# A change to a kernel

A Trainium2 kernel in Tile. Each change is traced through the code before it is run; then its result is given, and at the end why.

## The inputs

From the reference program:

~~~python
D_MODEL = 1024
BATCH = 1
SEQ = 512
DEPTH = 2
GRID_W = 64
CTX_LEN = 256
N_MIXERS = 2
EXPAND = 2
E_WIDTH = EXPAND * D_MODEL
HEAD_K = 128
N_HEADS = E_WIDTH // HEAD_K
HEAD_V = E_WIDTH // N_HEADS
CHUNK = 16
CONV_W = 31
EPS = 1e-6
kernel_name = "hgrn2_conformer_hybrid_dit"
_first_inputs = setup_inputs
_narrow_inputs = setup_inputs
_drawn_inputs = setup_inputs
def setup_inputs(seed: int = 0) -> dict:
    key = jax.random.key(seed)
    ks = jax.random.split(key, 20)
    n_a = (DEPTH + 1) // 2
    n_b = DEPTH // 2
    f32 = jnp.float32
    def w(k, shape, fan_in):
        return jax.random.normal(k, shape, f32) * fan_in ** -0.5
    def small(k, shape, s=0.02):
        return jax.random.normal(k, shape, f32) * s
    return {
        "x": jax.random.normal(ks[0], (BATCH, SEQ, D_MODEL), f32),
        "c": jax.random.normal(ks[1], (BATCH, D_MODEL), f32),
        "ctx": jax.random.normal(ks[2], (BATCH, CTX_LEN, D_MODEL), f32),
        "c_ctx": jax.random.normal(ks[3], (D_MODEL,), f32),
        "norm_g": 1.0 + small(ks[4], (DEPTH, D_MODEL)),
        "ada_w": w(ks[5], (DEPTH, D_MODEL, 3 * D_MODEL), D_MODEL),
        "ada_b": small(ks[6], (DEPTH, 3 * D_MODEL)),
        "hgrn_w_in": w(ks[7], (n_a, D_MODEL, 5 * E_WIDTH), D_MODEL),
        "hgrn_lb_logits": small(ks[8], (2, n_a, E_WIDTH), 0.1),
        "hgrn_norm_g": 1.0 + small(ks[9], (n_a, HEAD_V)),
        "hgrn_w_out": w(ks[10], (n_a, E_WIDTH, D_MODEL), E_WIDTH),
        "conv_w_in": w(ks[11], (n_b, D_MODEL, 3 * E_WIDTH), D_MODEL),
        "conv_b_in": small(ks[12], (n_b, 3 * E_WIDTH)),
        "conv_dw": w(ks[13], (n_b, CONV_W, E_WIDTH), CONV_W),
        "conv_dw_b": small(ks[14], (n_b, E_WIDTH)),
        "conv_ln_g": 1.0 + small(ks[15], (n_b, E_WIDTH)),
        "conv_ln_b": small(ks[16], (n_b, E_WIDTH)),
        "conv_w_out": w(ks[17], (n_b, E_WIDTH, D_MODEL), E_WIDTH),
        "conv_b_out": small(ks[18], (n_b, D_MODEL)),
        "final_norm_g": 1.0 + small(ks[19], (D_MODEL,)),
    }
def setup_inputs(seed=0):
    import zlib
    import numpy as np
    out = dict(_first_inputs(seed))
    spreads = {}
    factors = {}
    for name, (base, spread) in spreads.items():
        noise = np.random.default_rng([zlib.crc32(name.encode()), seed]).standard_normal(out[name].shape)
        drawn = base * np.exp(spread * noise) if base else spread * noise
        out[name] = __import__('jax').numpy.asarray(drawn.astype(out[name].dtype))
    for name, factor in factors.items():
        out[name] = (out[name] * factor).astype(out[name].dtype)
    return out
def setup_inputs(seed=0):
    out = dict(_narrow_inputs(seed))
    wider = {'ctx': 8.81,
     'c_ctx': 9.73,
     'norm_g': 5.02,
     'hgrn_norm_g': 6.29,
     'conv_b_in': 10.69,
     'conv_dw_b': 8.26,
     'conv_ln_g': 9.41,
     'conv_ln_b': 11.87,
     'conv_b_out': 6.23,
     'final_norm_g': 3.16}
    for name, times in wider.items():
        mean = out[name].mean()
        out[name] = (mean + times * (out[name] - mean)).astype(out[name].dtype)
    return out
def setup_inputs(seed=0):
    import zlib
    import numpy as np
    out = dict(_drawn_inputs(seed))
    spreads = {}
    factors = {}
    for name, (base, spread) in spreads.items():
        noise = np.random.default_rng([zlib.crc32(name.encode()), seed]).standard_normal(out[name].shape)
        drawn = base * np.exp(spread * noise) if base else spread * noise
        out[name] = __import__('jax').numpy.asarray(drawn.astype(out[name].dtype))
    for name, factor in factors.items():
        out[name] = (out[name] * factor).astype(out[name].dtype)
    return out
~~~

## The kernel

This version passes the check below. Parts that the changes do not touch are left out, as marked.

~~~python
from contextlib import ExitStack, nullcontext
import numpy as np
import concourse.bass as bass
import concourse.tile as tile
from concourse import mybir
from concourse._compat import with_exitstack
F32 = mybir.dt.float32
F32R = mybir.dt.float32r
U8 = mybir.dt.uint8
AF = mybir.ActivationFunctionType
ALU = mybir.AluOpType
PSUM = bass.MemoryType.PSUM
P = 128
D = 1024
KD = D // P
L = 512
LC = 256
LT = L + LC
E2 = 2048
NH = 16
NB = L // P
CH = 16
NCH = L // CH
EPS = 1e-6
GRID = 64
ROWS = L // GRID
TAPS = 31
NDFT = 79
NR = 1 + 3 * ((NDFT - 1) // 2)
EMAX = 2.0 ** 60
ZMIN = -41.0
EARLY, EARLY_LOADS, CTX_AT = 5, (3, 2, 0, 0), 2
RX_BUFS, RX_ENG, WE_ENG = 3, (0, 0, 1, 0, 0, 1, 0, 0), (0, 0, 0, 0, 0)
ORDER = (("sums", 0, ()), ("turn", 0, ()), ("pe", 0, (0, 1)), ("sums", 1, ()), ("pe", 0, (2,)), ("turn", 1, ()), ("pe", 0, (3, 4)),
         ("sums", 2, ()), ("pe", 1, (0,)), ("turn", 2, ()), ("pe", 1, (1, 2, 3)), ("sums", 3, ()), ("pe", 1, (4,)), ("rc", 0, ()),
         ("turn", 3, ()), ("pe", 2, (0, 1, 2, 3, 4)), ("ctx", 0, (0, 1, 2, 3, 4, 5, 6, 7)), ("pe", 3, (0, 1, 2, 3, 4)))
LAST_KQ = 1
ADA_RUN = 5
WARM = 8
FINAL = ((0, 2, 0), (2, 4, 0), (4, 6, 0))
SET_LN_EXP, SET_SILU = 6, 18
OUT_SETS = {2: (0, 1, 2, 3), 3: (4, 5), 5: (6, 7, 8, 9)}
C_RESET = 0
C_PRE = C_RESET + L
C_SUF = C_PRE + 256
C_IDN = C_SUF + 256
C_MASK = C_IDN + P
C_FWD = C_MASK + 5 * P
C_INV = C_FWD + P
C_TAP = C_INV + GRID
C_SEL = C_TAP + P
C_END = C_SEL + 2
def cut(ap, offset, dims):
    return bass.AP(tensor=ap.tensor, offset=ap.offset + offset, ap=[ap.ap[0]] + [list(d) for d in dims])
@with_exitstack
def hybrid_kernel(ctx: ExitStack, tc: tile.TileContext, xT, ctxT, cvec, consts, norm_g, ada_b, ada_a, ada_c,
# ... lines 57 to 60 left out
    V = nc.vector
    G = nc.gpsimd
    def load_table(index):
        return nc.scalar.add_instruction(mybir.InstLoadActFuncSet(name=f"I-{nc.next_id()}", act_func_set_id=index, ins=[], outs=[],
                                                                  engine=mybir.EngineType.Activation))
    load_table(SET_LN_EXP)
    cpool = ctx.enter_context(tc.tile_pool(name="cpool", bufs=1))
    wpool = ctx.enter_context(tc.tile_pool(name="wpool", bufs=3))
    hp = ctx.enter_context(tc.tile_pool(name="hp", bufs=1))
    l0 = ExitStack()
    ps_p = l0.enter_context(tc.tile_pool(name="ps_p", bufs=3, space=PSUM))
    ps_s = l0.enter_context(tc.tile_pool(name="ps_s", bufs=2, space=PSUM))
    ps_o = l0.enter_context(tc.tile_pool(name="ps_o", bufs=1, space=PSUM))
    ps_m = l0.enter_context(tc.tile_pool(name="ps_m", bufs=2, space=PSUM))
    p0 = l0.enter_context(tc.tile_pool(name="p0", bufs=1))
    x_sb = cpool.tile([P, KD, L], F32, name="x_sb")
    h_hi = cpool.tile([P, KD, L], F32R, name="h_hi")
    h_lo = cpool.tile([P, KD, L], F32R, name="h_lo")
    cv = cpool.tile([P, KD, 2], F32, name="cv")
    def load(dst, src):
        tc.keep_in_program_order(nc.sync.dma_start(out=dst, in_=src))
    load(cv, cvec)
    kc = p0.tile([P, C_MASK], F32, name="kc")
# ... lines 84 to 87 left out
    ng = cpool.tile([P, 2, KD], F32, name="ng")
    nc.gpsimd.dma_start(out=ng, in_=norm_g)
    ab = cpool.tile([P, 2, 24], F32, name="ab")
    nc.gpsimd.dma_start(out=ab, in_=ada_b)
    hng = cpool.tile([P, 1], F32, name="hng")
    lbl = cpool.tile([P, 2, NH], F32, name="lbl")
    ccols = cpool.tile([P, 5, NH], F32, name="ccols")
    outb = cpool.tile([P, 2, KD], F32, name="outb")
    ones = cpool.tile([P, P], F32, name="ones")
    V.memset(ones, 1.0)
    eps = cpool.tile([P, 1], F32, name="eps")
    V.memset(eps, EPS)
    ones_r = cpool.tile([P, P], F32R, name="ones_r")
    V.tensor_copy(out=ones_r, in_=ones)
    def sigmoid_of_exp(t, pool_min=True):
        (G if pool_min else V).tensor_scalar(out=t, in0=t, scalar1=EMAX, scalar2=None, op0=ALU.min)
        act(out=t, in_=t, func=AF.Ln, bias=1.0)
        act(out=t, in_=t, func=AF.Exp, scale=-1.0)
    sc = cpool.tile([P, KD, 2], F32, name="sc")
    act(out=sc, in_=cv, func=AF.Exp, scale=-1.0)
    sigmoid_of_exp(sc, False)
    V.tensor_tensor(out=sc, in0=sc, in1=cv, op=ALU.mult)
    mod_s = cpool.tile([P, KD, 2], F32, name="mod_s")
    mod_g = cpool.tile([P, KD, 2], F32, name="mod_g")
    ab1 = cpool.tile([P, KD], F32, name="ab1")
    V.tensor_scalar(out=ab1, in0=ab[:, 0, KD:2 * KD], scalar1=1.0, scalar2=None, op0=ALU.add)
    def split(pool, raw, shape, name, lo_eng, tags, bufs, hi_eng=None):
        hi = pool.tile([P] + shape, F32R, name=f"{name}_hi", tag=tags[0], bufs=bufs)
        if hi_eng:
            hi_eng.tensor_copy(out=hi, in_=raw)
        else:
            act(out=hi, in_=raw, func=AF.Copy)
        lo = pool.tile([P] + shape, F32R, name=f"{name}_lo", tag=tags[1], bufs=bufs)
        lo_eng.tensor_tensor(out=lo, in0=raw, in1=hi.bitcast(F32), op=ALU.subtract)
        return hi, lo
    def ada_sums(jj, raws, pool, scz, behind):
        ps = ps_m.tile([P, 512], F32, name=f"adaps{jj}", tag="ms")
        with behind():
            for kk, raw in enumerate(raws):
                for k in range(2):
                    c = (2 * kk + k) % 4
                    end = mm(ps[32 * c:32 * (c + 1)], lhsT=scz[:, 2 * kk + k, :], rhs=raw[:, k, :], start=(kk < 2), stop=(kk >= 2))
        row = pool.tile([P, 512], F32, name=f"adarow{jj}", tag="adarow", bufs=2)
        V.tensor_copy(out=row, in_=ps)
        return row, end
    def ada_turn(jj, row, sel, adat, behind):
        pt_ = cut(adat, 8 * jj, [[1, 8]])
        with behind():
            for i in range(4):
                end = mm(pt_[:, 2 * i:2 * i + 2], lhsT=row[:, i * P:(i + 1) * P], rhs=sel, start=True, stop=True)
        for i in range(2):
            j = 2 * jj + i
            V.tensor_scalar(out=mod_s[:, j, :], in0=pt_[:, 2 * i:2 * i + 2], scalar1=ab[:, 0, j:j + 1], scalar2=None, op0=ALU.add)
            V.tensor_scalar(out=mod_g[:, j, :], in0=pt_[:, 4 + 2 * i:6 + 2 * i], scalar1=ab1[:, j:j + 1],
                            scalar2=ng[:, 0, j:j + 1], op0=ALU.add, op1=ALU.mult)
        return end
    adac = cpool.tile([P, 32], F32, name="adac")
    def ada_pieces(cols, psp=ps_m):
        accs = []
        for col in cols:
            raw = wpool.tile([P, KD, P], F32, name=f"adb{col}", tag="raw")
            nc.sync.dma_start(out=raw, in_=ada_c[col])
            acc = wpool.tile([P, P], F32, name=f"adacc{col}", tag="adacc", bufs=ADA_RUN)
            V.tensor_scalar(out=acc, in0=raw[:, 0, :], scalar1=sc[:, 0, 0:1], scalar2=None, op0=ALU.mult)
            for k in range(1, KD):
                V.scalar_tensor_tensor(out=acc, in0=raw[:, k, :], scalar=sc[:, k, 0:1], in1=acc, op0=ALU.mult, op1=ALU.add)
            accs.append(acc)
        if not accs:
            return
        n, col = len(accs), cols[0]
        ps = psp.tile([P, 512], F32, name=f"adbps{col}", tag="ms")
        last = mm(ps[:, n - 1:n], lhsT=accs[-1], rhs=ones[:, 0:1], start=True, stop=True)
        with tc.issue_after(last.ins):
            for i in range(n - 1):
                mm(ps[:, i:i + 1], lhsT=accs[i], rhs=ones[:, 0:1], start=True, stop=True)
        lay, c0 = (0, 16 + col) if col < 8 else (1, col - 8)
        V.tensor_tensor(out=adac[:, col:col + n], in0=ps[:, 0:n], in1=ab[:, lay, c0:c0 + n], op=ALU.add)
    def rms_rstd(src, T, pool, psp, name, engs, behind=nullcontext):
        acc = {}
        for k in range(KD):
            e = engs[k]
            sq = pool.tile([P, T], F32, name=f"{name}_sq{k}", tag=f"sq{T}" if e in acc else f"acc{e}{T}", bufs=RX_BUFS if e in acc else 1)
# ... lines 170 to 175 left out
        ps = psp.tile([P, 512], F32, name=f"{name}_ss", tag="ms")
        for i, t in enumerate(acc):
            with behind():
                mm(ps[:, :T], lhsT=ones, rhs=t, start=(i == 0), stop=(i == len(acc) - 1))
        act(out=acc[0], in_=ps[:, :T], func=AF.Ln, scale=1.0 / D, bias=eps)
        act(out=acc[0], in_=acc[0], func=AF.Exp, scale=-0.5)
        return acc[0]
    def modulate_with(t, src, k, gcol, scol, r, hi, lo):
        V.scalar_tensor_tensor(out=t, in0=src, scalar=gcol, in1=r, op0=ALU.mult, op1=ALU.mult)
        act(out=hi[k], in_=t, func=AF.Identity, bias=scol)
        V.scalar_tensor_tensor(out=lo[k], in0=t, scalar=scol, in1=hi[k].bitcast(F32), op0=ALU.add, op1=ALU.subtract)
    def modulate(t, k, gcol, scol, hi, lo):
        act(out=hi[k], in_=t, func=AF.Identity, scale=gcol, bias=scol)
        V.tensor_scalar(out=t, in0=t, scalar1=gcol, scalar2=scol, op0=ALU.mult, op1=ALU.add)
        V.tensor_tensor(out=lo[k], in0=t, in1=hi[k].bitcast(F32), op=ALU.subtract)
    def wpiece(src, shape, name, lo_eng, hi_eng=None):
        raw = wpool.tile([P] + shape, F32, name=f"{name}_raw", tag="raw")
        nc.sync.dma_start(out=raw, in_=src)
        return split(wpool, raw, shape, name, lo_eng, ("whi", "wlo"), 3, hi_eng)
    with l0:
        hc_t = [hp.tile([P, KD // 2, LC], F32R, name=f"hc{i}", tag=f"hc{i}") for i in range(4)]
        hc_hi, hc_lo = ([hc_t[i + k // 4][:, k % 4, :] for k in range(KD)] for i in (0, 2))
        hx_hi, hx_lo = ([t[:, k, :] for k in range(KD)] for t in (h_hi, h_lo))
        masks = p0.tile([P, 5, P], U8, name="masks")
        a1s = [p0.tile([P, L], F32, name=f"a1_{i}") for i in range(2)]
        a2s = [p0.tile([P, L], F32, name=f"a2_{i}") for i in range(1)]
        for t in a1s + a2s:
            V.memset(t, 0.0)
        with tc.tile_pool(name="pinit", bufs=1) as pi:
            mk = pi.tile([P, 5, P], F32, name="mk")
            sel = pi.tile([P, 2], F32, name="sel")
            nc.gpsimd.dma_start(out=sel, in_=consts[:, C_SEL:C_END])
            scz = pi.tile([P, KD, 32], F32, name="scz")
            V.memset(scz, 0.0)
            V.tensor_copy(out=scz[:, :, 0:2], in_=sc)
            wsrc = [w_in[2, 0, 0], w_in[3, 0, 0], w_in[2, 0, 1], w_in[0, 0, 0], w_in[0, 0, 1]]
            araws, wraws, todo = [], [], list(range(EARLY))
            for jj in range(4):
                araws.append([pi.tile([P, 2, 512], F32, name=f"ada{jj}_{kk}", tag="araw", bufs=8) for kk in range(4)])
                if jj == 0:
                    for i in range(4):
                        load(x_sb[:, 2 * i:2 * i + 2, :], xT[:, 2 * i:2 * i + 2, :])
                for kk in range(4):
                    load(araws[jj][kk], ada_a[jj, kk])
                for i in todo[:EARLY_LOADS[jj]]:
                    wraws.append(wpool.tile([P, KD, P], F32, name=f"we{i}_raw", tag="raw"))
                    load(wraws[i], wsrc[i])
                todo = todo[EARLY_LOADS[jj]:]
                if jj == CTX_AT:
                    c_sb = pi.tile([P, KD, LC], F32, name="c_sb")
# ... lines 226 to 228 left out
            load(mk, consts[:, C_MASK:C_FWD].rearrange("p (a b) -> p a b", a=5))
            early, end = [], None
            adat = ps_o.tile([P, 512], F32, name="adat", tag="o")
            for i in range(WARM):
                mm(adat, lhsT=ones, rhs=a2s[0], start=True, stop=True)
            def behind():
                return tc.issue_after(end.ins) if end else nullcontext()
            def early_weight():
                i = len(early)
                pool, tags, bufs = (wpool, ("whi", "wlo"), 3) if i < 3 else (pi, ("ehi", "elo"), EARLY - 3)
                w = split(pool, wraws[i], [KD, P], f"we{i}", (V, G)[WE_ENG[i]], tags, bufs)
                pspool, tag = (ps_p, "pj") if i < 3 else (ps_s, "sc")
                early.append((w, pspool.tile([P, 512], F32, name=f"pe{i}", tag=tag)))
            def early_products(jj, which):
                got = None
                for i in which:
                    (hi, lo), ps = early[i]
                    with behind():
                        for k in (2 * jj, 2 * jj + 1):
                            mm(ps, lhsT=hi[:, k, :], rhs=h_hi[:, k, :], start=(k == 0), stop=False)
                            mm(ps, lhsT=hi[:, k, :], rhs=h_lo[:, k, :], start=False, stop=False)
                            got = mm(ps, lhsT=lo[:, k, :], rhs=h_hi[:, k, :], start=False, stop=(k == KD - 1))
                return got
            rs = rms_rstd([x_sb[:, k, :] for k in range(KD)], L, pi, ps_m, "rx", RX_ENG)
            rows = {}
            for step, n, which in ORDER:
                if step == "sums":
                    rows[n], end = ada_sums(n, araws[n], pi, scz, behind)
                elif step == "turn":
                    end = ada_turn(n, rows[n], sel, adat, behind)
                    for k in (2 * n, 2 * n + 1):
                        t = pi.tile([P, L], F32, name=f"xn{k}", tag="nn", bufs=4)
                        if n:
                            modulate_with(t, x_sb[:, k, :], k, mod_g[:, k, 0:1], mod_s[:, k, 0:1], rs, hx_hi, hx_lo)
                        else:
                            V.tensor_tensor(out=t, in0=x_sb[:, k, :], in1=rs, op=ALU.mult)
                            modulate(t, k, mod_g[:, k, 0:1], mod_s[:, k, 0:1], hx_hi, hx_lo)
                elif step == "pe":
                    while len(early) <= which[-1]:
                        early_weight()
                    end = early_products(n, which)
                elif step == "rc":
                    rc = rms_rstd([c_sb[:, k, :] for k in range(KD)], LC, pi, ps_m, "rc", (0,) * KD, behind)
                else:
                    for k in which:
                        modulate_with(c_sb[:, k, :], c_sb[:, k, :], k, mod_g[:, k, 1:2], mod_s[:, k, 1:2], rc, hc_hi, hc_lo)
            nc.gpsimd.dma_start(out=hng, in_=hnorm_g)
            nc.gpsimd.dma_start(out=lbl, in_=lb_logits)
# ... lines 277 to 279 left out
            lb = cpool.tile([P, 2, NH], F32, name="lb")
            lbe = cpool.tile([P, 2, NH], F32, name="lbe")
            V.tensor_tensor(out=lbe, in0=lbl, in1=lbl, op=ALU.subtract)
            act(out=lbe, in_=lbe, func=AF.Exp)
            V.reciprocal(out=lb, in_=lbe)
            V.tensor_tensor(out=lbe, in0=lbe, in1=lb, op=ALU.mult)
            V.tensor_tensor(out=lb, in0=lbe, in1=lbe, op=ALU.subtract)
            lb1 = cpool.tile([P, 2, NH], F32, name="lb1")
            V.tensor_scalar(out=lb1, in0=lb, scalar1=-1.0, scalar2=1.0, op0=ALU.mult, op1=ALU.add)
            lnl = cpool.tile([P, 2, NH], F32, name="lnl")
            V.tensor_scalar(out=lnl, in0=lb1, scalar1=1.0 / EMAX, scalar2=None, op0=ALU.max)
            act(out=lnl, in_=lnl, func=AF.Ln)
        pt = l0.enter_context(tc.tile_pool(name="pt", bufs=1))
        def proj(w, rhi, rlo, T, name):
            hi, lo = w
            ps = ps_p.tile([P, 512], F32, name=name, tag="pj")
            for k in range(KD):
                mm(ps[:, :T], lhsT=hi[:, k, :], rhs=rhi[k], start=(k == 0), stop=False)
                mm(ps[:, :T], lhsT=hi[:, k, :], rhs=rlo[k], start=False, stop=False)
            for k in range(KD):
                mm(ps[:, :T], lhsT=lo[:, k, :], rhs=rhi[k], start=False, stop=(k == KD - 1))
            return ps
        def proj_v(ws, lhi, llo, t, name):
            ps = ps_p.tile([P, 512], F32, name=name, tag="pj")
            c = slice(t * P, (t + 1) * P)
            for k in range(KD):
                hi, lo = ws[k // 4]
                mm(ps[:, :256], lhsT=lhi[k][:, c], rhs=hi[:, k % 4, :], start=(k == 0), stop=False)
                mm(ps[:, :256], lhsT=llo[k][:, c], rhs=hi[:, k % 4, :], start=False, stop=False)
            for k in range(KD):
                hi, lo = ws[k // 4]
                mm(ps[:, :256], lhsT=lhi[k][:, c], rhs=lo[:, k % 4, :], start=False, stop=(k == KD - 1))
            return ps
        def silu_of(ps, t, name):
            e = pt.tile([P, L], F32, name=f"{name}_e", tag="se", bufs=2)
            V.tensor_scalar(out=t, in0=ps, scalar1=ZMIN, scalar2=None, op0=ALU.max)
            act(out=e, in_=t, func=AF.Exp, scale=-1.0)
            act(out=e, in_=e, func=AF.Ln, bias=1.0)
            act(out=e, in_=e, func=AF.Exp, scale=-1.0)
            V.tensor_tensor(out=t, in0=t, in1=e, op=ALU.mult)
        og, wt = {}, []
        def gla(h, j, sg, qs, v):
            n = f"h{h}"
            sigmoid_of_exp(sg)
            gt = pt.tile([P, 2, LT], F32, name=f"{n}_gt", tag="gt", bufs=1)
# ... lines 325 to 329 left out
            ec = pt.tile([P, 2, LC], F32, name=f"{n}_ec", tag="ec", bufs=1)
# ... lines 331 to 337 left out
            for d in range(2):
                act(out=ec[:, d], in_=ec[:, d], func=AF.Exp, bias=lnl[:, d, h:h + 1])
            V.scalar_tensor_tensor(out=ec, in0=sg[:, :, L:LT], scalar=1.0, in1=ec, op0=ALU.subtract, op1=ALU.mult, reverse0=True)
            pst_ = ps_m.tile([P, 4, P], F32, name=f"{n}_ct", tag="ms")
            for d in range(2):
# ... lines 343 to 345 left out
            place = (lambda name, tag, w: hp.tile([P, 2, w], F32, name=f"{n}_{name}", tag=tag)) if h == NH - 1 else (
                lambda name, tag, w: pt.tile([P, 2, w], F32, name=f"{n}_{name}", tag=name, bufs=1))
            S = place("S", "hc3", L).rearrange("p d (b v) -> p d b v", b=NB)
            cj = slice(j * P, (j + 1) * P)
            p_ = ps_m.tile([P, 512], F32, name=f"{n}_s0", tag="ms")
# ... lines 351 to 355 left out
            tot = pt.tile([P, 258], F32, name=f"{n}_tot", tag="tot", bufs=1)
            G.memset(tot[:, 0:258:257], 0.0)
            ref = pt.tile([P, 2, 2, NCH], F32, name=f"{n}_ref", tag="ref", bufs=1)
# ... lines 359 to 362 left out
            te2 = cut(tot, 1, [[128, 2], [1, NCH]])
            G.tensor_tensor(out=ref[:, 1], in0=te2, in1=rr, op=ALU.subtract)
            pre = pt.tile([P, 2, 4, NCH], F32, name=f"{n}_pre", tag="pre", bufs=1)
            suf = pt.tile([P, 2, 4, NCH], F32, name=f"{n}_suf", tag="suf", bufs=1)
# ... lines 367 to 371 left out
            fac = pt.tile([P, 2, 2, 4, NCH], F32, name=f"{n}_fac", tag="fac", bufs=2)
# ... lines 373 to 379 left out
            dec = pt.tile([P, 2, NB], F32, name=f"{n}_dec", tag="dec", bufs=1)
# ... lines 381 to 383 left out
            f16 = pt.tile([P, NCH], F32, name=f"{n}_f16", tag="f16", bufs=1)
# ... lines 385 to 387 left out
            gx = cut(g0, 0, [[LT, 2], [CH, NCH], [1, CH]])
            V.tensor_tensor(out=gx, in0=gx, in1=cut(ref, 0, [[NCH, 2], [1, NCH], [0, CH]]), op=ALU.subtract)
            df = gt[:, :, 0:L]
            qh, kh, kb = place("qh", "hc0", L), place("kh", "hc1", L), place("kb", "hc2", 3 * P)
# ... lines 392 to 394 left out
            V.tensor_tensor(out=qh, in0=qh, in1=cut(qs, 0, [[0, 2], [1, L]]), op=ALU.mult)
            V.scalar_tensor_tensor(out=kh, in0=sg[:, :, 0:L], scalar=1.0, in1=kh, op0=ALU.subtract, op1=ALU.mult, reverse0=True)
            V.tensor_tensor(out=cut(kb, 0, [[3 * P, 2], [CH, 24], [1, CH]]), in0=cut(kh, 0, [[L + P, 2], [CH, 24], [1, CH]]),
                            in1=cut(fac, 256 + 3 * NCH, [[128 + 8, 2], [1, 24], [0, CH]]), op=ALU.mult)
            for d in range(2):
                p_ = ps_m.tile([P, 512], F32, name=f"{n}_kt{d}", tag="ms")
# ... lines 401 to 403 left out
                p2 = ps_m.tile([P, 512], F32, name=f"{n}_pp{d}", tag="ms")
# ... lines 405 to 417 left out
            def level_operands(lev):
# ... lines 419 to 421 left out
                kl = pt.tile([P, L], F32, name=f"{n}_kl{lev}", tag="se" if halves and lev == 0 else "lk", bufs=2)
                if lev == 0:
                    dd = [[2 * w, ng_], [w, 2], [1, CH]]
                    V.tensor_tensor(out=cut(kl, 0, dd), in0=cut(kh, 0, [[2 * w, ng_], [w + L, 2], [1, CH]]),
                                    in1=cut(f16, 0, [[2, ng_], [1, 2], [0, CH]]), op=ALU.mult)
                    return kl, None
                ql = pt.tile([P, L], F32, name=f"{n}_ql{lev}", tag="lq", bufs=2)
                for half in range(2):
# ... lines 430 to 434 left out
                    V.tensor_tensor(out=cut(kl, o, dd), in0=cut(kh, o + half * L, dd), in1=cut(fac, 256 + fo + half * 128, fd),
                                    op=ALU.mult)
                return kl, ql
            def level0_queries(o, w):
                return cut(qh, L + o, [[2 * CH, w // (2 * CH)], [CH - L, 2], [1, CH]])
            def masked(acc, p_, c0, m):
                V.copy_predicated(out=cut(acc, 0, [[P, NB], [1, P]]), mask=cut(masks, m * P, [[0, NB], [1, P]]),
                                  data=cut(p_, c0, [[P, NB], [1, P]]))
            if halves:
                HB = P // 2
                ops = {lev: level_operands(lev) for lev in (2, 1, 0)}
                pz_, pd_, px_ = (pool.tile([P, 512], F32, name=f"{n}_{x}", tag=tag)
                                 for pool, x, tag in ((ps_s, "s0d", "sc"), (ps_m, "sdb", "ms"), (ps_s, "sx", "sc")))
                first = None
                def half_products(out, col, lhs, rhs):
                    nonlocal first
                    for b in range(NB):
                        for i in range(2):
                            o = b * P + i * HB
                            c = col(b, i)
                            got = mm(out[i * HB:(i + 1) * HB, c:c + HB], lhsT=lhs(o), rhs=rhs(b, i), start=True, stop=True)
                            first = first or got
                with nullcontext():
                    half_products(pz_, lambda b, i: b * HB, lambda o: ops[0][0][:, o:o + HB], lambda b, i: level0_queries(b * P + i * HB, HB))
                    with tc.issue_after(first.ins):
                        for d, (t, c0) in enumerate(((pz_, 2 * P), (pd_, 0))):
                            half_products(t, lambda b, i: c0 + b * HB, lambda o: kh[:, d, o:o + HB],
# ... lines 462 to 472 left out
            else:
                for lev in (1, 2, 0):
                    kl, ql = level_operands(lev)
                    p_ = ps_s.tile([P, 512], F32, name=f"{n}_sc{lev}", tag="sc")
# ... lines 477 to 480 left out
                for d in range(2):
                    p_ = ps_s.tile([P, 512], F32, name=f"{n}_dg{d}", tag="sc")
# ... lines 483 to 486 left out
            A = pt.tile([P, L], F32, name=f"{n}_A", tag="lq", bufs=2)
# ... lines 488 to 491 left out
            po = (ps_s if h == NH - 1 else ps_o).tile([P, 512], F32, name=f"{n}_o", tag="sc" if h == NH - 1 else "o")
            first = mm(po[:, 0:P], lhsT=v[:, 0, cj], rhs=A[:, 0:P], start=True, stop=False)
            with tc.issue_after(first.ins):
                for b in range(NB):
                    bs = slice(b * P, (b + 1) * P)
# ... lines 497 to 501 left out
        def readout(h, po, gs):
            n = f"h{h}"
            sq = pt.tile([P, L], F32, name=f"{n}_sq", tag="osq", bufs=1)
            act(out=sq, in_=po, func=AF.Square)
            if h >= NH - 2:
                tag, bufs = (("v", 2), ("gt", 1))[h - NH + 2]
                hl = pt.tile([P, 2, L], F32R, name=f"{n}_ohl", tag=tag, bufs=bufs)
                hi, lo = hl[:, 0, :], hl[:, 1, :]
            else:
                hi = pt.tile([P, L], F32R, name=f"{n}_oh", tag="oh", bufs=4)
                lo = pt.tile([P, L], F32R, name=f"{n}_ol", tag="ol", bufs=4)
            pr = ps_m.tile([P, 512], F32, name=f"{n}_ms", tag="ms")
            if h == NH - 1:
                mm(pr, lhsT=ones, rhs=sq, start=True, stop=True)
            else:
                act(out=hi, in_=sq, func=AF.Copy)
                V.tensor_tensor(out=lo, in0=sq, in1=hi.bitcast(F32), op=ALU.subtract)
                mm(pr, lhsT=ones_r, rhs=hi, start=True, stop=False)
                mm(pr, lhsT=ones_r, rhs=lo, start=False, stop=True)
# ... lines 521 to 524 left out
            act(out=hi, in_=sq, func=AF.Copy)
            V.tensor_tensor(out=lo, in0=sq, in1=hi.bitcast(F32), op=ALU.subtract)
            og[h] = (hi, lo)
        def out_proj(hs, then=None):
            n = len(hs)
            for mq in range(4):
                hi, lo = wpiece(w_out[mq, :, hs[0]:hs[0] + n, :], [n, 256], f"wo{hs[0]}_{mq}", V)
                for mi in range(2):
                    m = mq * 2 + mi
                    c = slice(mi * P, (mi + 1) * P)
                    ps = ps_p.tile([P, 512], F32, name=f"op{hs[0]}_{m}", tag="pj")
# ... lines 536 to 541 left out
                    if then:
                        then(m)
            return end
        def proj_z(gi, j):
            sg = pt.tile([P, 2, LT], F32, name=f"sg{gi}_{j}", tag="sg", bufs=2)
            for d in range(2):
                if gi == 0 and 2 * j + d < 3:
                    w, ps = early[2 * j + d]
                else:
                    w = wpiece(w_in[2 + d, gi, j], [KD, P], f"wz{gi}_{d}{j}", V)
                    ps = proj(w, hx_hi, hx_lo, L, f"pz{gi}_{d}{j}")
                act(out=sg[:, d, 0:L], in_=ps, func=AF.Exp, scale=-1.0)
                ps = proj(w, hc_hi, hc_lo, LC, f"pc{gi}_{d}{j}")
                act(out=sg[:, d, L:LT], in_=ps[:, :LC], func=AF.Exp, scale=-1.0)
            return sg
        def proj_silu(part, gi, j, tag):
            if gi == 0 and part == 0 and 3 + j < EARLY:
                ps = early[3 + j][1]
            else:
                w = wpiece(w_in[part, gi, j], [KD, P], f"w{tag}{gi}_{j}", V)
                ps = proj(w, hx_hi, hx_lo, L, f"p{tag}{gi}_{j}")
            t = pt.tile([P, L], F32, name=f"{tag}s{gi}_{j}", tag=f"{tag}s", bufs=2)
            silu_of(ps, t, f"{tag}{gi}_{j}")
            return t
        def proj_values(gi):
            ws = [wpiece(w_v[gi, kh], [4, 256], f"wv{gi}_{kh}", V) for kh in range(2)]
            v = pt.tile([P, 6, 256], F32, name=f"v{gi}", tag="v", bufs=2)
            for t in range(6):
                if t < NB:
                    ps = proj_v(ws, hx_hi, hx_lo, t, f"pv{gi}_{t}")
                else:
                    ps = proj_v(ws, hc_hi, hc_lo, t - NB, f"pv{gi}_{t}")
                act(out=v[:, t, :], in_=ps[:, :256], func=AF.Copy)
            return v
        m1 = cpool.tile([P, KD], F32, name="m1")
        for gi in range(8):
            h = 2 * gi
            if gi == 7:
                V.tensor_scalar(out=m1, in0=adac[:, 16:24], scalar1=1.0, scalar2=None, op0=ALU.add)
                V.tensor_tensor(out=m1, in0=m1, in1=ng[:, 1, :], op=ALU.mult)
            if gi < 7:
# ... lines 583 to 592 left out
            else:
                sg, qs = [], []
                for j in range(2):
                    sg.append(proj_z(gi, j))
                    qs.append(proj_silu(0, gi, j, "q"))
                v = proj_values(gi)
                parts = [gla(h + j, j, sg[j], qs[j], v) for j in range(2)]
# ... lines 600 to 607 left out
                xg = [pt.tile([P, 3, L], F32, name=f"xg{i}", tag="sg", bufs=2) for i in range(2)]
                xg = [xg[k // 3][:, k % 3, :] for k in range(6)]
                xg += [pt.tile([P, L], F32, name=f"xg{k}", tag="qs", bufs=2) for k in (6, 7)]
                acc = pt.tile([P, L], F32, name="r1_acc", tag="osq", bufs=1)
                last = []
                def square(m):
# ... lines 614 to 616 left out
                    else:
                        sq = pt.tile([P, L], F32, name=f"r1_sq{m}", tag="lq" if m >= KD - 2 else "lk", bufs=2)
# ... lines 619 to 621 left out
                        else:
                            last.append(sq)
                    if m < KD - 1:
                        act(out=xg[m], in_=x, func=AF.Copy, scale=m1[:, m:m + 1])
                end = out_proj([14, 15], square)
                ps = ps_o.tile([P, 512], F32, name="r1_ss", tag="o")
                for i, t in enumerate([acc] + last):
                    end = mm(ps, lhsT=ones, rhs=t, start=(i == 0), stop=(i == len(last)))
                tap = pt.tile([P, P], F32, name="tap", tag="ec", bufs=1)
                nc.sync.dma_start(out=tap, in_=consts[:, C_TAP:C_SEL])
                for i in range(2):
                    dw = hp.tile([TAPS, E2 // 2], F32, name=f"dw{i}", tag=f"hc{i}")
                    nc.sync.dma_start(out=dw, in_=c_dw[:, i * 1024:(i + 1) * 1024])
                    t = hp.tile([P, 2, 512], F32, name=f"wt{i}", tag=f"hc{2 + i}")
                    for k in range(2):
                        p_ = ps_m.tile([P, 512], F32, name=f"wtp{2 * i + k}", tag="ms")
                        with tc.issue_after(end.ins) if i else nullcontext():
                            mm(p_[:NR], lhsT=tap[:TAPS, :NR], rhs=dw[:, k * 512:(k + 1) * 512], start=True, stop=True)
                        V.tensor_copy(out=t[:NR, k], in_=p_[:NR])
                        wt.append(t[:, k])
                rs = pt.tile([P, L], F32, name="r1_rs", tag="se", bufs=2)
                act(out=rs, in_=ps, func=AF.Ln, scale=1.0 / D, bias=eps)
                act(out=rs, in_=rs, func=AF.Exp, scale=-0.5)
                act(out=xg[-1], in_=x_sb[:, KD - 1, :], func=AF.Copy, scale=m1[:, KD - 1:KD])
                for k in range(KD):
                    V.tensor_tensor(out=xg[k], in0=xg[k], in1=rs, op=ALU.mult)
                    act(out=h_hi[:, k, :], in_=xg[k], func=AF.Identity, bias=adac[:, 8 + k:9 + k])
                    V.scalar_tensor_tensor(out=h_lo[:, k, :], in0=xg[k], scalar=adac[:, 8 + k:9 + k], in1=h_hi[:, k, :].bitcast(F32),
                                           op0=ALU.add, op1=ALU.subtract)
            ada_pieces(list(range(*((0, 4, 8, 12, 15, 18, 21, 24, 24)[gi:gi + 2]))))
    with ExitStack() as l1:
        pa = l1.enter_context(tc.tile_pool(name="pa", bufs=4, space=PSUM))
        pf = l1.enter_context(tc.tile_pool(name="pf", bufs=2, space=PSUM))
        pm = l1.enter_context(tc.tile_pool(name="pm", bufs=2, space=PSUM))
        p1 = l1.enter_context(tc.tile_pool(name="p1", bufs=1))
        tr = p1.tile([P, C_TAP - C_FWD], F32, name="tr")
        nc.sync.dma_start(out=tr, in_=consts[:, C_FWD:C_TAP])
        fraw, inv = tr[:, 0:P], tr[:, P:P + GRID]
        f_hi = p1.tile([P, P], F32R, name="f_hi")
        f_lo = p1.tile([P, 2, P], F32R, name="f_lo")
        V.memset(f_lo.bitcast(F32), 0.0)
        V.tensor_copy(out=f_hi, in_=fraw)
        for i in range(2):
            o = slice(i * GRID, (i + 1) * GRID)
            V.tensor_tensor(out=f_lo[o, i, :], in0=fraw[o], in1=f_hi[o].bitcast(F32), op=ALU.subtract)
        inv_hi, inv_lo = (p1.tile([P, 2, P], F32R, name=f"inv_{x}") for x in ("hi", "lo"))
        for t in (inv_hi, inv_lo):
            V.memset(t.bitcast(F32), 0.0)
        for i in range(2):
            c = slice(i * GRID, (i + 1) * GRID)
            V.tensor_copy(out=inv_hi[:NR, i, c], in_=inv[:NR])
            V.tensor_tensor(out=inv_lo[:NR, i, c], in0=inv[:NR], in1=inv_hi[:NR, i, c].bitcast(F32), op=ALU.subtract)
        eye1 = p1.tile([P, P], F32, name="eye1")
        nc.sync.dma_start(out=eye1, in_=consts[:, C_IDN:C_IDN + P])
        yt = {}
        stats = [p1.tile([P, 4, 6], F32, name=f"st{t}") for t in range(NB)]
        with tc.tile_pool(name="pu", bufs=1) as pu:
            for g in range(4):
                bb = pu.tile([P, 2, 512], F32, name=f"bb{g}", tag="bb", bufs=1)
                nc.gpsimd.dma_start(out=bb, in_=c_bab[:, 0:2, g * 512:(g + 1) * 512].partition_broadcast(P))
                bd = pu.tile([P, 1, 512], F32, name=f"bd{g}", tag="bd", bufs=1)
                nc.gpsimd.dma_start(out=bd, in_=c_bab[:, 2:3, g * 512:(g + 1) * 512].partition_broadcast(P))
                sgl = [pu.tile([P, 512], F32, name=f"sgl{g}_{t}", tag="sgl", bufs=4) for t in range(NB)]
                u = [pu.tile([P, 512], F32R, name=f"u{g}_{r}", tag="u", bufs=8) for r in range(ROWS)]
                for part in (1, 0):
                    pss = [pa.tile([P, 512], F32, name=f"pa{part}_{g}_{t}", tag="pa") for t in range(NB)]
                    first, late = g == 0 and part == 1, []
                    for kq in range(4):
                        hi, lo = wpiece(c_in[part, g, kq], [2, 512], f"ci{part}_{g}_{kq}", G if first or kq % 2 == 0 else V,
                                        G if first and kq < 3 else None)
                        for t in range(NB):
                            c = slice(t * P, (t + 1) * P)
                            for k in range(2):
                                mm(pss[t], lhsT=h_hi[:, 2 * kq + k, c], rhs=hi[:, k, :], start=(kq == 0 and k == 0), stop=False)
                                mm(pss[t], lhsT=h_hi[:, 2 * kq + k, c], rhs=lo[:, k, :], start=False, stop=False)
                            if first:
                                continue
                            for k in range(2):
                                mm(pss[t], lhsT=h_lo[:, 2 * kq + k, c], rhs=hi[:, k, :], start=False, stop=(kq == 3 and k == 1))
                        if first:
                            late.append((kq, hi))
                            for q, w in late if kq == 3 else late[:-1]:
                                for t in range(NB):
# ... lines 705 to 708 left out
                    for t in range(NB):
# ... lines 710 to 714 left out
                        else:
                            ta = pu.tile([P, 512], F32, name=f"ta{g}_{t}", tag="ta", bufs=2)
                            V.tensor_tensor(out=ta, in0=pss[t], in1=bb[:, 0, :], op=ALU.add)
                            V.tensor_tensor(out=ta, in0=ta, in1=sgl[t], op=ALU.mult)
                            for i in range(2):
                                own, other = slice(i * GRID, (i + 1) * GRID), slice((1 - i) * GRID, (2 - i) * GRID)
                                r = 2 * t + i
                                act(out=u[r][own], in_=ta[own], func=AF.Copy)
                                V.tensor_tensor(out=u[r][other], in0=ta[own], in1=u[r][own].bitcast(F32), op=ALU.subtract)
                prs = {}
                for t in range(NB + 1):
                    for i in range(2 if t < NB else 0):
                        r = 2 * t + i
                        ps = pf.tile([P, 512], F32, name=f"pf{g}_{r}", tag="pf")
                        mm(ps, lhsT=f_hi, rhs=u[r], start=True, stop=False)
                        end = mm(ps, lhsT=f_lo[:, i, :], rhs=u[r], start=False, stop=True)
                        pr = pu.tile([P, 512], F32, name=f"pr{g}_{r}", tag="pr", bufs=2)
                        V.tensor_tensor(out=pr[:NR], in0=ps[:NR], in1=wt[g][:NR], op=ALU.mult)
                        hi = pu.tile([P, 512], F32R, name=f"prh{g}_{r}", tag="prh", bufs=3)
                        act(out=hi[:NR], in_=pr[:NR], func=AF.Copy)
                        lo = pu.tile([P, 512], F32R, name=f"prl{g}_{r}", tag="prl", bufs=3)
                        (V, G)[i].tensor_tensor(out=lo[:NR], in0=pr[:NR], in1=hi[:NR].bitcast(F32), op=ALU.subtract)
                        prs[r] = hi, lo
                    if t == 0:
                        continue
                    py = pm.tile([P, 512], F32, name=f"py{g}_{t - 1}", tag="ms")
                    with tc.issue_after(end.ins):
                        for i in range(2):
                            hi, lo = prs[2 * t - 2 + i]
# ... lines 744 to 746 left out
                    yt[t - 1, g] = p1.tile([P, 512], F32, name=f"yt{g}_{t - 1}", tag="y", bufs=20)
# ... lines 748 to 750 left out
        pg = l1.enter_context(tc.tile_pool(name="pg", bufs=1))
        mv = pg.tile([P, NB, 2], F32, name="mv")
        for t in range(NB):
            V.bn_aggr(out=mv[:, t, :], in_=stats[t].rearrange("p a b -> p (a b)"))
        rst = pg.tile([P, NB, 1], F32, name="rst")
        act(out=rst, in_=mv[:, :, 1:2], func=AF.Ln, bias=eps)
        act(out=rst, in_=rst, func=AF.Exp, scale=-0.5)
        for g in range(4):
            for t in range(NB):
                V.tensor_scalar(out=yt[t, g], in0=yt[t, g], scalar1=mv[:, t, 0:1], scalar2=rst[:, t, :], op0=ALU.subtract, op1=ALU.mult)
        rstd = pg.tile([P, L], F32, name="rstd")
        zhi, zlo = [], []
        zl = [hp.tile([P, 2, L], F32R, name=f"zl{i}", tag=f"hc{i}") for i in range(4)]
        for ct in range(NH):
            w = wpiece(c_gate[ct], [KD, P], f"cg{ct}", (V, G)[ct % 2])
            ps = pa.tile([P, 512], F32, name=f"pgt{ct}", tag="pa")
# ... lines 767 to 771 left out
            gate = p1.tile([P, L], F32, name=f"gate{ct}", tag="gate", bufs=4)
            act(out=gate, in_=ps, func=AF.Silu, bias=ccols[:, 1, ct:ct + 1])
            ps = pm.tile([P, 512], F32, name=f"pt{ct}", tag="ms")
            for t in range(NB):
                nc.tensor.transpose(ps[:, t * P:(t + 1) * P], yt[t, ct // 4][:, (ct % 4) * P:(ct % 4 + 1) * P], eye1)
            y = pg.tile([P, L], F32, name=f"y{ct}", tag="yc", bufs=4)
            act(out=y, in_=ps, func=AF.Silu, scale=ccols[:, 2, ct:ct + 1], bias=ccols[:, 3, ct:ct + 1])
            V.tensor_tensor(out=gate, in0=gate, in1=y, op=ALU.mult)
            zhi.append(p1.tile([P, L], F32R, name=f"zhi{ct}", tag="y", bufs=20))
            act(out=zhi[ct], in_=gate, func=AF.Copy)
            zlo.append(zl[ct // 2][:, ct % 2, :] if ct < 8 else pg.tile([P, L], F32R, name=f"zlo{ct}", tag="zlo", bufs=8))
            V.tensor_tensor(out=zlo[ct], in0=gate, in1=zhi[ct].bitcast(F32), op=ALU.subtract)
        tc.keep_in_program_order(load_table(SET_LN_EXP))
        gb = pg.tile([P, KD], F32, name="gb")
        V.tensor_tensor(out=gb, in0=adac[:, 24:32], in1=outb[:, 0, :], op=ALU.mult)
        for m in range(KD):
            act(out=x_sb[:, m, :], in_=x_sb[:, m, :], func=AF.Identity, bias=gb[:, m:m + 1])
        fs = pg.tile([P, L], F32, name="fs")
        squares = {}
        def residual(ps, m, c):
# ... lines 792 to 795 left out
            else:
                if m not in squares:
                    squares[m] = pg.tile([P, L], F32, name=f"fsq{m}", tag="lsq", bufs=4)
# ... lines 799 to 804 left out
        def finish(j, tok):
            pss = pf.tile([P, 512], F32, name=f"fss{j}", tag="pf")[:, :LC]
# ... lines 807 to 821 left out
        for mq in range(4):
            last = mq == 3
            parts = [slice(i * LC, (i + 1) * LC) for i in range(2)] if last else [slice(0, L)]
            ps2 = [[pa.tile([P, 512], F32, name=f"cop{mq}_{mi}_{j}", tag="pa") for mi in range(2)] for j in range(len(parts))]
            ws = []
            for kq in range(4):
                ws.append(wpiece(c_out[mq, :, 4 * kq:4 * kq + 4, :], [4, 256], f"co{mq}_{kq}", V if kq % 2 else G))
                if last and LAST_KQ <= kq < 3:
                    continue
# ... lines 831 to 847 left out
def _constants():
# ... lines 849 to 868 left out
    B = np.concatenate([np.ones((1, GRID)), ur + ui, ur, ui])
    A = np.concatenate([np.ones((1, TAPS)), wr, wi - wr, wr + wi])
    cr, ci = 2 * np.cos(au) / n, -2 * np.sin(au) / n
    C = np.concatenate([np.ones((1, GRID)) / n, cr + ci, ci, -cr])
# ... lines 873 to 878 left out
    return k
def _layout(x, c, ctx, c_ctx, norm_g, ada_w, ada_b, hgrn_w_in, hgrn_lb_logits, hgrn_norm_g, hgrn_w_out, conv_w_in, conv_b_in,
            conv_dw, conv_dw_b, conv_ln_g, conv_ln_b, conv_w_out, conv_b_out, final_norm_g):
    def cols(a, n):
        return a.reshape(a.shape[:-1] + (n, P))
# ... lines 884 to 907 left out
def kernel(**inputs):
    import concourse.bacc as _bacc
    from concourse.bass_utils import run_bass_kernel_spmd as _run
    arrays = {f"in_{k}": v for k, v in _layout(**{k: np.asarray(v) for k, v in inputs.items()}).items()}
    nc = _bacc.Bacc("TRN2", target_bir_lowering=False, num_devices=1, dynamic_dma_scratch_size=8192)
    args = [nc.dram_tensor(k, v.shape, mybir.dt.from_np(v.dtype), kind="ExternalInput").ap() for k, v in arrays.items()]
    args.append(nc.dram_tensor("out_0", (P, KD, L), F32, kind="ExternalOutput").ap())
    with tile.TileContext(nc, schedule_with_timeline_sim=True) as tc:
        hybrid_kernel(tc, *args)
    r = _run(nc, [arrays], core_ids=[0])
    got = np.asarray(r.results[0]["out_0"])
    return np.ascontiguousarray(got.transpose(1, 0, 2).reshape(D, L).T)[None]
~~~

## The check

Each version is built for the chip and then run in the instruction-level simulator with its race detector on. The run must end, and the outputs must be finite and agree with the reference within bounds. A version can fail by a data race, a semaphore race, a deadlock, NaN or inf, wrong values, a read of memory that it has not written, or a refusal by the build. The simulator fills memory that was never written with NaN and refuses most reads of bytes that still belong to an earlier tile. Tile gives a tile its slot at its first write; tiles of one tag take their slots in the order in which the code first writes them, while other ready work may be reordered; a deadlock over slots is found when the kernel is built.

## Change 1, to the kernel above

~~~diff
--- before.py
+++ after.py
@@ -32,8 +32,8 @@
 EARLY, EARLY_LOADS, CTX_AT = 5, (3, 2, 0, 0), 2
 RX_BUFS, RX_ENG, WE_ENG = 3, (0, 0, 1, 0, 0, 1, 0, 0), (0, 0, 0, 0, 0)
 ORDER = (("sums", 0, ()), ("turn", 0, ()), ("pe", 0, (0, 1)), ("sums", 1, ()), ("pe", 0, (2,)), ("turn", 1, ()), ("pe", 0, (3, 4)),
-         ("sums", 2, ()), ("pe", 1, (0,)), ("turn", 2, ()), ("pe", 1, (1, 2, 3)), ("sums", 3, ()), ("pe", 1, (4,)), ("rc", 0, ()),
-         ("turn", 3, ()), ("pe", 2, (0, 1, 2, 3, 4)), ("ctx", 0, (0, 1, 2, 3, 4, 5, 6, 7)), ("pe", 3, (0, 1, 2, 3, 4)))
+         ("sums", 2, ()), ("pe", 1, (0,)), ("turn", 2, ()), ("pe", 1, (1, 2, 3, 4)), ("sums", 3, ()), ("rc", 0, ()),
+         ("pe", 2, (0,)), ("turn", 3, ()), ("pe", 2, (1, 2, 3, 4)), ("ctx", 0, (0, 1, 2, 3, 4, 5, 6, 7)), ("pe", 3, (0, 1, 2, 3, 4)))
 LAST_KQ = 1
 ADA_RUN = 5
 WARM = 8
@@ -111,14 +111,15 @@
     mod_g = cpool.tile([P, KD, 2], F32, name="mod_g")
     ab1 = cpool.tile([P, KD], F32, name="ab1")
     V.tensor_scalar(out=ab1, in0=ab[:, 0, KD:2 * KD], scalar1=1.0, scalar2=None, op0=ALU.add)
-    def split(pool, raw, shape, name, lo_eng, tags, bufs, hi_eng=None):
+    def split(pool, raw, shape, name, lo_eng, tags, bufs, hi_eng=None, lo_behind=None):
         hi = pool.tile([P] + shape, F32R, name=f"{name}_hi", tag=tags[0], bufs=bufs)
         if hi_eng:
             hi_eng.tensor_copy(out=hi, in_=raw)
         else:
             act(out=hi, in_=raw, func=AF.Copy)
         lo = pool.tile([P] + shape, F32R, name=f"{name}_lo", tag=tags[1], bufs=bufs)
-        lo_eng.tensor_tensor(out=lo, in0=raw, in1=hi.bitcast(F32), op=ALU.subtract)
+        with tc.issue_after(lo_behind.ins) if lo_behind else nullcontext():
+            lo_eng.tensor_tensor(out=lo, in0=raw, in1=hi.bitcast(F32), op=ALU.subtract)
         return hi, lo
     def ada_sums(jj, raws, pool, scz, behind):
         ps = ps_m.tile([P, 512], F32, name=f"adaps{jj}", tag="ms")
@@ -187,7 +188,7 @@
     def modulate(t, k, gcol, scol, hi, lo):
         act(out=hi[k], in_=t, func=AF.Identity, scale=gcol, bias=scol)
         V.tensor_scalar(out=t, in0=t, scalar1=gcol, scalar2=scol, op0=ALU.mult, op1=ALU.add)
-        V.tensor_tensor(out=lo[k], in0=t, in1=hi[k].bitcast(F32), op=ALU.subtract)
+        return V.tensor_tensor(out=lo[k], in0=t, in1=hi[k].bitcast(F32), op=ALU.subtract)
     def wpiece(src, shape, name, lo_eng, hi_eng=None):
         raw = wpool.tile([P] + shape, F32, name=f"{name}_raw", tag="raw")
         nc.sync.dma_start(out=raw, in_=src)
@@ -211,7 +212,7 @@
             wsrc = [w_in[2, 0, 0], w_in[3, 0, 0], w_in[2, 0, 1], w_in[0, 0, 0], w_in[0, 0, 1]]
             araws, wraws, todo = [], [], list(range(EARLY))
             for jj in range(4):
-                araws.append([pi.tile([P, 2, 512], F32, name=f"ada{jj}_{kk}", tag="araw", bufs=8) for kk in range(4)])
+                araws.append([pi.tile([P, 2, 512], F32, name=f"ada{jj}_{kk}", tag="araw", bufs=16) for kk in range(4)])
                 if jj == 0:
                     for i in range(4):
                         load(x_sb[:, 2 * i:2 * i + 2, :], xT[:, 2 * i:2 * i + 2, :])
@@ -236,7 +237,7 @@
             def early_weight():
                 i = len(early)
                 pool, tags, bufs = (wpool, ("whi", "wlo"), 3) if i < 3 else (pi, ("ehi", "elo"), EARLY - 3)
-                w = split(pool, wraws[i], [KD, P], f"we{i}", (V, G)[WE_ENG[i]], tags, bufs)
+                w = split(pool, wraws[i], [KD, P], f"we{i}", (V, G)[WE_ENG[i]], tags, bufs, lo_behind=first if i == 2 else None)
                 pspool, tag = (ps_p, "pj") if i < 3 else (ps_s, "sc")
                 early.append((w, pspool.tile([P, 512], F32, name=f"pe{i}", tag=tag)))
             def early_products(jj, which):
@@ -262,7 +263,7 @@
                             modulate_with(t, x_sb[:, k, :], k, mod_g[:, k, 0:1], mod_s[:, k, 0:1], rs, hx_hi, hx_lo)
                         else:
                             V.tensor_tensor(out=t, in0=x_sb[:, k, :], in1=rs, op=ALU.mult)
-                            modulate(t, k, mod_g[:, k, 0:1], mod_s[:, k, 0:1], hx_hi, hx_lo)
+                            first = modulate(t, k, mod_g[:, k, 0:1], mod_s[:, k, 0:1], hx_hi, hx_lo)
                 elif step == "pe":
                     while len(early) <= which[-1]:
                         early_weight()
~~~

### Trace

1. Hunks, in order.
- `ORDER`: `("pe", 1, (4,))` is merged into `("pe", 1, (1, 2, 3, 4))` before `("sums", 3, ())`. `("pe", 2, (0, ...))` is divided: weight 0 goes before `("turn", 3, ())`, the rest after.
- `split` gains `lo_behind`. The `lo` subtraction then runs inside `tc.issue_after(lo_behind.ins)`.
- `modulate` returns its last VectorE instruction.
- Tag `araw` in pool `pi` goes from 8 slots to 16, tile `[P, 2, 512]` F32.
- `early_weight` passes `lo_behind=first if i == 2 else None`.
- The turn step binds `first` when `n` is 0.

2. `ORDER`: does each product group still cover all of k, in order? Group `pe n` covers k = 2n and 2n+1 for five accumulators.
- For n=0 the sets are (0,1), (2), (3,4).
- For n=1 they are (0), then (1,2,3,4).
- For n=2 they are (0), then (1,2,3,4).
- For n=3 all five come last.
- Accumulator 0 therefore sees k = 0,1 | 2,3 | 4,5 | 6,7. `start=(k == 0)` falls on its first matmul and `stop=(k == KD - 1)` on its last. Accumulator 4 sees the same order.
- Each accumulator has its own PSUM tile (three in `ps_p`, two in `ps_s`), so no start flag clears another group's bits. Coverage is intact.

3. Does the early `("pe", 2, (0,))` read columns not yet written? It reads `h_hi[:, 4, :]` and `h_hi[:, 5, :]`, with the `h_lo` twins. These are written in turn 2 by `for k in (2 * n, 2 * n + 1)`, and `("turn", 2, ())` precedes it in the list. The merged `pe 1 (4)` reads k = 2,3 from turn 1, and `early[4]` was made by `("pe", 0, (3, 4))`. Both reads are of data written earlier.

4. Can the TensorE ordering edges close a cycle? Sums 3 sits behind `pe 1`. The rc matmul and `pe 2 (0)` both sit behind sums 3. Turn 3 sits behind `pe 2 (0)`, which needs only turn 2's modulation. Turn 3 needs `rows[3]`, copied from sums 3. Nothing in `pe 2 (0)` depends on turn 3. The `adarow` tag has 2 slots: row 2 reuses row 0's slot after turn 0, and row 3 reuses row 1's after turn 1, both earlier in the list. The edges run forward only.

5. Is `first` bound when used? `early_weight` evaluates `first` only for i == 2, at `("pe", 0, (2,))`, the fifth step. `("turn", 0, ())` is the second step and binds it twice; the k=1 return value remains. The name belongs to the enclosing kernel function, where `first, late = g == 0 and part == 1, []` rebinds it much later. `gla` has its own `first = None`. The value passed is the k=1 subtraction, so `.ins` is valid in the same way as `last.ins` elsewhere.

6. Can the new VectorE edge deadlock? Weight 2 has `WE_ENG[2]` = 0, so its subtraction is on VectorE, the engine of `first`. Turn 0 depends on `rs`, on `ada_turn(0, ...)` and on x; none of these needs weight 2. Raw loads 3 and 4 reuse the three `raw` slots and wait for weights 0 and 1, whose subtractions carry no edge. No path runs from weight 2's `lo` back to `first`. Operands are unchanged, so legality does not move.

7. `araw` slots: do 16 tiles behave as data? Four passes of `araws.append([... for kk in range(4)])` make 16 tiles. With 16 slots each has its own, so no reuse wait remains and loads for jj = 2 and 3 no longer wait for sums 0 and 1. As ordering this only removes waits.

8. As space: one tile is 2 × 512 × 4 = 4096 bytes per partition. The tag grows from 32768 to 65536 bytes. Does that fit? Pools open at that point are `cpool`, `wpool`, `hp`, `p0` and `pi`; `pt` opens later.
- `cpool`: `x_sb`, `h_hi` and `h_lo` at 16384 each = 49152. The small tiles padded to 32 bytes are `cv` 64, `ng` 64, `ab` 192, `hng` 32, `lbl` 128, `ccols` 320, `outb` 64, `ones` 512, `eps` 32, `ones_r` 512, `sc`, `mod_s` and `mod_g` 192, `ab1` 32, `adac` 128, `lb`, `lbe`, `lb1` and `lnl` 512, `m1` 32: together 2816. Sum 51968.
- `wpool`: `raw`, `whi` and `wlo`, 3 × 4096 each = 36864, and `adacc` 5 × 512 = 2560. Sum 39424.
- `hp`: four tags of 4096 = 16384.
- `p0`: `kc` has `C_MASK` = 512 + 256 + 256 + 128 = 1152 columns, 4608 bytes. `masks` is 640, `a1s` 4096, `a2s` 2048. Sum 11392.
- These four give 119168.

9. Pool `pi`:
- `mk` 2560, `sel` 32, `scz` 1024: 3616.
- `araw` 65536; `c_sb` 8 × 256 × 4 = 8192.
- `ehi` and `elo`, `EARLY - 3` = 2 slots of 4096 each: 16384.
- x statistics: `acc0512` and `acc1512` at 2048 each (`RX_ENG` holds both 0 and 1), `sq512` 3 × 2048: 10240.
- ctx statistics: `acc0256` 1024, `sq256` 3 × 1024: 4096.
- `adarow` 2 × 2048 = 4096; `nn` 4 × 2048 = 8192.
- Sum 120352.

10. Total 119168 + 120352 = 239520 bytes per partition. The Trainium skill's SBUF page gives 224 KiB active per partition on trn2, which is 229376 bytes, before descriptor scratch. The kernel asks for `dynamic_dma_scratch_size=8192`, leaving at most 221184. The overrun is 18336 bytes against that and 10144 even with no scratch.

11. Is the sum itself credible against the passing version? With 8 slots the total is 206752, which fits 221184 and also the about 208 KiB that remain after a 16 KiB scratch. The passing code agrees. Partly omitted code (lines 84–87, 226–228 and part of `rms_rstd`) can add tiles but cannot shrink the printed ones. Could the 16 tiles share slots anyway? `bufs=16` gives the tag 16 slots, and the enclosing `with` keeps `pi` open across all of them while the other four pools stay open. The excess stands.

12. Weighing. The reorder, the new edge and the `first` binding all close. The enlarged `araw` tag asks for more SBUF than a partition holds, on every schedule and before anything runs. The forecast is that the build refuses for lack of space.

Verdict before the run: the build refuses it (chance of passing: 5 in 100).

### Result

The version was refused by the build.

~~~text
ValueError: Not enough space for pool "pinit" with 117.53125 kb per partition, max_allocated=0 in MemoryType.SB. There was 99.46875 kb per partition left
  Pool allocated at kernel.py:205
  line 917, in kernel: hybrid_kernel(tc, *args)
~~~

## Trying a fix

Steps 9 and 10 found it: 117.53125 kb is `pi`'s 120352 bytes, against 99.46875 kb left, so 18.0625 kb over. One `araw` slot is 4 kb, so `bufs=16` must lose five; eleven keeps the deeper prefetch without shrinking other tags.

~~~diff
--- before.py
+++ after.py
@@ -213,5 +213,5 @@
             araws, wraws, todo = [], [], list(range(EARLY))
             for jj in range(4):
-                araws.append([pi.tile([P, 2, 512], F32, name=f"ada{jj}_{kk}", tag="araw", bufs=16) for kk in range(4)])
+                araws.append([pi.tile([P, 2, 512], F32, name=f"ada{jj}_{kk}", tag="araw", bufs=11) for kk in range(4)])
                 if jj == 0:
                     for i in range(4):
~~~

Eleven slots bring `pinit` to 97.53125 kb, which fits in 99.46875 kb; twelve would not. Slot waits return: the last load of jj = 2 and the loads of jj = 3 wait for reads by sums 0 and 1. Those sums need only earlier loads, so no cycle closes. The remaining risk is a fault of the reorder or the new VectorE edge, which the refusal would have hidden; steps 2 to 6 give no sign of one. Chance of passing: 91 in 100.

The patched version passed the check.

The run confirms the 11 slots, and with them the new `ORDER` and edge build and run together; neither was tested alone, and the patched version was not run on a chip. The patch cures the fault for the check. It gives up part of the prefetch: five of the 16 loads still wait for a slot, where eight did before the change. No other place needs mending.

## Why change 1 failed

The rule comes from the message: a pool must fit in the space left per partition while the pools opened before it stay open. `cpool`, `wpool`, `hp` and `p0` stay open around `pi`. Before the change, `bufs=8` protected these lines: it held `pinit` to 85.53125 kb. With 11 slots 1.9375 kb is to spare.

On a chip. The build refuses this version, so no program exists and nothing reaches a chip.

The trace in hindsight. Steps 8 to 10 decided it. Step 10 is false in its overrun: "The overrun is 18336 bytes"; the message gives 18496. The limit is therefore 160 bytes under step 10's 221184, if the pools outside `pinit` take step 8's 119168. The totals built on step 8, 239520 in step 10 and 206752 in step 11, then stand, and the 160 bytes change no conclusion. Step 9's sum lacked nothing. The pass of the patched version shows that the reordered `ORDER`, the new edge and `first` build and run, as steps 2 to 6 held. It does not show them with 16 slots, which was not run.

To carry over. When a change raises `bufs` of a tag, multiply the added slots by the tile's bytes per partition and add up every pool open at that point against what the partition has left.
